# A change to a kernel

A Trainium2 kernel in raw Bass. Each change is traced through the code before it is run; then its result is given, and at the end why.

## The inputs

From the reference program:

~~~python
D_MODEL = 1024
BATCH = 1
SEQ = 512
DEPTH = 1
DEC_BATCH = 8
DEC_SEQ = 4
PAST_LEN = 4096
PAGE_SIZE = 128
CONF_DIM = D_MODEL // 2
CONF_KW = 31
SSM_DINNER = D_MODEL
SSM_HEADDIM = 64
SSM_HEADS = SSM_DINNER // SSM_HEADDIM
SSM_GROUPS = 2
SSM_DSTATE = 128
SSM_KW = 4
SSM_CHUNK = 128
SSM_CONV_DIM = SSM_DINNER + 2 * SSM_GROUPS * SSM_DSTATE
GMLP_DIM = D_MODEL // 2
GMLP_GROUPS = 4
GMLP_CHUNK = 128
D_FF = 2816
FFN_KW = 3
N_BRANCH = 3
EPS = 1e-6
IN_DIM = 2 * CONF_DIM + SSM_DINNER + SSM_CONV_DIM + SSM_HEADS + 2 * GMLP_DIM
kernel_name = "hybrid_conformer_ssd_gmlp_decoder_step"
~~~

The reference program's inputs, by name, type and shape:

~~~text
x_prompt: float32 [1, 512, 1024]
x_sample: float32 [8, 4, 1024]
state_conv_a: float32 [1, 8, 30, 512]
state_ssm: float32 [1, 8, 16, 64, 128]
state_conv_ssm: float32 [1, 8, 3, 1536]
state_conv_ffn: float32 [1, 8, 2, 2816]
norm1_g: float32 [1, 1024]
w_in: float32 [1, 1024, 4624]
w_gate: float32 [1, 1024, 3072]
b_gate: float32 [1, 3072]
conf_conv_w: float32 [1, 31, 512]
conf_conv_b: float32 [1, 512]
conf_ln_g: float32 [1, 512]
conf_ln_b: float32 [1, 512]
conf_w_out: float32 [1, 512, 1024]
ssm_conv_w: float32 [1, 4, 1536]
ssm_conv_b: float32 [1, 1536]
ssm_dt_bias: float32 [1, 16]
ssm_a_log: float32 [1, 16]
ssm_d: float32 [1, 16]
ssm_norm_g: float32 [1, 1024]
ssm_w_out: float32 [1, 1024, 1024]
gmlp_ln_g: float32 [1, 512]
gmlp_ln_b: float32 [1, 512]
gmlp_w_s: float32 [1, 4, 128, 128]
gmlp_b_s: float32 [1, 4, 128]
gmlp_w_out: float32 [1, 512, 1024]
w_o: float32 [1, 1024, 1024]
norm2_g: float32 [1, 1024]
ffn_w_up: float32 [1, 1024, 5632]
ffn_conv_w: float32 [1, 3, 2816]
ffn_conv_b: float32 [1, 2816]
ffn_w_down: float32 [1, 2816, 1024]
final_norm_g: float32 [1024]
~~~

## The kernel

This version passes the check below. Parts that the changes do not touch are left out, as marked.

~~~python
from contextlib import ExitStack
import numpy as np
import concourse.bass as bass
from concourse import mybir
F32 = mybir.dt.float32
F32R = mybir.dt.float32r
ACT = mybir.ActivationFunctionType
ALU = mybir.AluOpType
P = 128
D, SEQ, NB, TS = 1024, 512, 8, 4
SMP = NB * TS
TOK = SEQ + SMP
HALF = TOK // 2
KD = D // P
CONF, CKW = 512, 31
HEADS, HD, STATE, SKW, XBC = 16, 64, 128, 4, 1536
FF, FKW = 2816, 3
NF = FF // P
FFA = 12
FFB = NF - FFA
CH = 128
NCH = SEQ // CH
EPS = 1e-6
SLOTS = 4
WARM = (24, 2, 3, 8)
SAMPLES_AFTER = (0, 0, 0, 1, 1, 2, 2, 2)
H0_BUFS = 4
TAPS_A = (7, 7)
TAPS_V = 6
TAPS_U = (3, 5, 5, 2)
TAPS_X = (5, 4, 5, 2, 3, 2, 2, 3, 3, 3, 1, 0)
TAPS_G2 = 3
GMLP_LOADS = 2 + NB
HEADS_AFTER = (0, 0, 0, 0, 0, 2, 2, 0, 2, 2, 2, 0, 2, 2, 2, 0, 0)
ELEM = KD * P
PHASES = [
# ... lines 37 to 50 left out
    def __init__(self, name, quads, kb, per_block, quad0, pair0):
        self.name, self.quads, self.kb, self.per_block = name, quads, kb, per_block
        self.quad0, self.pair0 = quad0, pair0
        self.pairs_per_quad = 2 // per_block
    def pair(self, i, s):
        if self.per_block == 2:
            return i + self.pair0
        return i * 2 + (self.pair0 + s // 2)
    def acc(self, s):
        return s // 2 if self.per_block == 2 else s % 2
def phases():
    out, q, p = {}, 0, 0
    for name, quads, kb, per_block in PHASES:
        out[name] = Phase(name, quads, kb, per_block, q, p)
        q += quads
        p += quads * (2 // per_block)
    return out
PARAM_BLOCKS = [("norm1_g", KD), ("b_gate", 3 * KD), ("conf_w", 4 * CKW), ("conf_b", 4), ("conf_ln_g", 4),
# ... lines 69 to 75 left out
N_PARAM = _n
def line(k):
    return k - 1 + SEQ + NB * (k - 1 + TS)
def loop(e, lo, hi, body):
    if hi - lo == 1:
        body(lo)
    elif hi > lo:
        with e.Fori(lo, hi) as i:
            body(i)
def wait(e, sem, value):
    if isinstance(value, int) and value <= 0:
        return
    e.wait_ge(sem, value)
def pick(t, j):
    if isinstance(j, int):
        return t[:, j]
    v = t[:, bass.ds(j, 1)]
    names = "abcdef"[:len(v.shape) - 2]
    return v.rearrange(f"p o {' '.join(names)} -> p (o {names[0]}) {' '.join(names[1:])}")
def build(nc, ins, outs):
    ph = phases()
    order = [x[0] for x in PHASES]
    with ExitStack() as ctx:
        def sb(name, shape, dt=F32):
            return ctx.enter_context(nc.sbuf_tensor(name, shape, dt))
        sems = {}
        def sem(name):
            if name not in sems:
                sems[name] = ctx.enter_context(nc.semaphore(name))
            return sems[name]
# ... lines 106 to 131 left out
        with ExitStack() as early:
            part0, part1, part2 = (early.enter_context(nc.sbuf_tensor(f"part{n}", [P, 8 * TOK], F32))
# ... lines 134 to 165 left out
        def param(name, j):
            if isinstance(j, int):
                return params[:, PARAM_AT[name] + j:PARAM_AT[name] + j + 1]
            return params[:, bass.ds(j + PARAM_AT[name], 1)]
        def T(r, n=TOK):
            return temps[:, r, 0:n]
        def head_decay(h):
            return T(2 + h % 4, SEQ)
        dt_rows = temps[0:HEADS, 5, 0:TOK]
        def norm_block(j):
            return T((4, 5, 2, 3)[j % 4])
        accs = ctx.enter_context(nc.psum_tensor("accs", [P, 2, 2, 512], F32))
        misc = ctx.enter_context(nc.psum_tensor("misc", [P, 4, 512], F32))
        stat = misc[:, 0:2, 0:HALF]
        def acc(a):
            return accs[:, a, :, 0:HALF]
        def halves(ap):
            return ap.rearrange("p (h n) -> p h n", h=2)
        def acc_pieces(a):
            return [accs[:, a, 0, 0:HALF], accs[:, a, 1, 0:SEQ - HALF],
                    accs[:, a, 1, SEQ - HALF:HALF].rearrange("p (b t) -> p b t", b=NB)]
        def samples(ln, start, k):
            return ln[:, start:start + NB * (k - 1 + TS)].rearrange("p (b t) -> p b t", b=NB)
        def acc_tails(a, k):
            n = k - 1
            v = accs[:, a, 1, SEQ - HALF - n:HALF - n + TS] if n < TS else None
            return v.rearrange("p (g t) -> p g t", t=TS)[:, :, 0:n]
        def line_pieces(ln, k):
            return [ln[:, k - 1:k - 1 + HALF], ln[:, k - 1 + HALF:k - 1 + SEQ],
                    samples(ln, k - 1 + SEQ, k)[:, :, k - 1:]]
        def conv_pieces(cv, k):
            return [cv[:, 0:HALF], cv[:, HALF:SEQ], samples(cv, SEQ, k)[:, :, k - 1:]]
# ... lines 198 to 218 left out
        def load_quad(sp, p, i):
            for s in range(SLOTS):
                src, j = w_src(p.name, i, s)
                n = p.kb[s] * P
                wait(sp, w_lo[s], i + p.quad0)
                ap = src[j] if isinstance(j, int) else src[bass.ds(j, 1)].rearrange("o p n -> (o p) n")
                sp.dma_start(w_raw[:, s, 0:n], ap).then_inc(w_landed[s], 16)
        def load_phase(sp, name, first=0):
            p = ph[name]
            loop(sp, first, p.quads, lambda i: load_quad(sp, p, i))
        def split_hi(act, p, i, s):
            n = p.kb[s] * P
            act.wait_ge(w_landed[s], i * 16 + (p.quad0 + 1) * 16)
            act.activation(w_split[:, s, 0, 0:n], w_raw[:, s, 0:n], ACT.Copy).then_inc(w_hi[s], 1)
        def split_lo(e, p, i, s):
            n = p.kb[s] * P
            e.wait_ge(w_hi[s], i + (p.quad0 + 1))
            e.tensor_tensor(w_split[:, s, 1, 0:n], w_raw[:, s, 0:n], w_split[:, s, 0, 0:n].bitcast(F32),
                               ALU.subtract).then_inc(w_lo[s], 1)
        def head_groups():
            out, h = [], 0
            for n in HEADS_AFTER:
                out.append(range(h, h + n))
                h += n
            assert h == HEADS
            return out
        def sample_groups():
            out, b = [], 0
            for n in SAMPLES_AFTER:
                out.append(range(b, b + n))
                b += n
            assert b == NB
            return out
# ... lines 252 to 261 left out
        def after(p):
            at = order.index(p.name)
            return (ph[order[at + 1]], 0) if at + 1 < len(order) else None
        def act_phase(act, name, evac, unroll=False, between=None):
            p = ph[name]
            if unroll:
                for i in range(p.quads - 1):
                    act_quad(act, p, i, (p, i + 1), evac, between)
            else:
                loop(act, 0, p.quads - 1, lambda i: act_quad(act, p, i, (p, i + 1), evac, between))
            act_quad(act, p, p.quads - 1, after(p), evac, between)
# ... lines 273 to 291 left out
        def pe_phase(pe, name, rhs, ready=None):
            p = ph[name]
            if ready is not None:
                pe_quad(pe, p, 0, rhs, ready)
            loop(pe, 0 if ready is None else 1, p.quads, lambda i: pe_quad(pe, p, i, rhs))
        def tokens(half):
            return slice(half * HALF, (half + 1) * HALF)
        def h_rhs(s, k, part, half):
            return h_split[:, k, part, tokens(half)]
        def gmlp_at(k):
            return k, 4 + k
        def conf_at(k):
            return 8 + k, 12 + k
        def ssm_at(k):
            return 16 + k, k
        def mixed_at(k):
            return (8 + k, 12 + k) if k < 4 else (k - 4, k)
        def parts_of(at):
            return lambda j: (branch[:, at(j)[0]], branch[:, at(j)[1]])
        def h_parts(j):
            return h_split[:, j, 0], h_split[:, j, 1]
        def nth(name):
            return ("n1", "gl", "cf", "ns", "n2", "nf").index(name) + 1
        def branch_rhs(at):
            return lambda s, k, part, half: branch[:, at(k)[part], tokens(half)]
        def merge_rhs(at):
            return lambda s, k, part, half: (h_rhs if s % 2 == 0 else branch_rhs(at))(s, k, part, half)
        def down_rhs(kb):
            return lambda s, k, part, half: branch[:, 12 * part + kb * (s % 2) + k, tokens(half)]
        def sum_bank(b, g):
            return (0, 3, 1)[(2 * b + g) % 3]
        def decayed(e, b, g):
            hv = h0[b % H0_BUFS][:, g * 512:(g + 1) * 512].rearrange("p (h d) -> p h d", h=8)
            last = T(5, 512).rearrange("p (h i) -> p h i", h=HEADS)[:, g * 8:(g + 1) * 8, TS * b + TS - 1:TS * b + TS]
            return e.tensor_tensor(hv, hv, last.to_broadcast([P, 8, HD]), ALU.mult)
# ... lines 327 to 369 left out
            def load_h0(b):
                sp.dma_start(h0[b % H0_BUFS], ins["state_ssm"][b]).then_inc(sem(f"h0_landed{b % H0_BUFS}"), 16)
# ... lines 372 to 408 left out
                def quad(i, ahead):
                    for r in range(2):
                        work(i, r)
                        if ahead is not None:
                            split_lo(pool, ahead[0], ahead[1], 2 * r)
                            split_lo(pool, ahead[0], ahead[1], 2 * r + 1)
                loop(pool, 0, p.quads - 1, lambda i: quad(i, (p, i + 1)))
                quad(p.quads - 1, after(p))
            def nothing(i, r):
                pass
            def history(hist, f, par, k, conv, taps, done):
                wait(pool, conv, f * taps - taps)
                pool.tensor_copy(samples(temps[:, par], k - 1 + SEQ, k)[:, :, 0:k - 1], pick(hist, f)).then_inc(done, 1)
            def tails(tail, f, par, k, done):
                n = k - 1
                dst = pick(tail, f)
                pool.tensor_copy(dst[:, 0:n], temps[:, par, SEQ:SEQ + n]).then_inc(done, 1)
                pool.tensor_copy(dst[:, n:].rearrange("p (b t) -> p b t", b=NB),
                                 samples(temps[:, par], n + SEQ, k)[:, :, TS:]).then_inc(done, 1)
            pool.memset(eps[:, :], EPS).then_inc(sem("eps_set"), 1)
            pool.memset(temps[0:64, 5, 0:TOK], 0.0).then_inc(sem("rows_zero"), 1)
            pool.memset(line_a[:, :, 0:CKW - 1], 0.0).then_inc(sem("zeros_a"), 1)
            def lo_odd(name, dst):
                for j in range(1, KD, 2):
                    pool.wait_ge(sem(name + "_hi"), j + 1)
                    hi, lo = dst(j)
                    pool.tensor_tensor(lo, norm_block(j), hi.bitcast(F32), ALU.subtract).then_inc(sem(name + "_lo_odd"), 1)
            split_lo(pool, ph["A"], 0, 0)
            split_lo(pool, ph["A"], 0, 1)
            lo_odd("n1", h_parts)
            split_lo(pool, ph["A"], 0, 2)
            split_lo(pool, ph["A"], 0, 3)
            pool.wait_ge(acc_free[1], 4)
            pool.memset(temps[:, 0:2, 0:SKW - 1], 0.0).then_inc(sem("zeros_x"), 1)
            def merge(name):
                p = ph[name]
                def work(i, r):
                    j = i * 2 + r
                    pool.wait_ge(acc_free[0], p.pair(i, 2 * r) + 1)
                    pool.wait_ge(acc_free[1], p.pair(i, 2 * r) + 1)
                    pool.tensor_tensor(T(2), T(r), T(2), ALU.mult).then_inc(sem("gated"), 1)
                    pool.wait_ge(sem("gated"), j + 1)
                    pool.tensor_tensor(pick(mixed, j), pick(mixed, j), T(2), ALU.add).then_inc(sem("merged"), 1)
                pool_phase(name, work)
            for s in range(SLOTS):
                split_lo(pool, ph["G0"], 0, s)
            def decay_states(b):
                if b == 0:
                    pool.wait_ge(sem("s_exp"), 2)
                pool.wait_ge(sem("s_off"), b + 1)
                decayed(pool, b, 0).then_inc(sem("h0_decayed"), 1)
            p = ph["Z"]
            for i in range(p.quads):
                for s in range(SLOTS):
                    q, j = (p, i + 1) if i + 1 < p.quads else after(p)
                    split_lo(pool, q, j, s)
                    for b in sample_groups()[4 * i + s]:
                        decay_states(b)
            pool.wait_ge(sem("stored_h"), 16)
            lo_odd("ssm", parts_of(ssm_at))
            merge("G1")
            pool_phase("WO", nothing)
            lo_odd("n2", h_parts)
            pool.memset(temps[:, 0:2, 0:FKW - 1], 0.0).then_inc(sem("zeros_f"), 1)
            history(hist_f, 0, 0, FKW, sem("f_conv"), FKW, sem("f_hist"))
            history(hist_f, 1, 1, FKW, sem("f_conv"), FKW, sem("f_hist"))
            def up(name, f0):
                p = ph[name]
                def work(i, r):
                    f = i * 2 + (f0 + r)
                    pool.wait_ge(acc_free[0], p.pair(i, 2 * r) + 1)
                    tails(tail_f, f, r, FKW, sem("tail_f"))
                    if not (isinstance(f, int) and f + 2 >= NF):
                        history(hist_f, i * 2 + (f0 + r + 2), r, FKW, sem("f_conv"), FKW, sem("f_hist"))
                pool_phase(name, work)
            up("U1", 0)
            pool_phase("D1", nothing)
            up("U2", FFA)
            pool_phase("D2", nothing)
        @block.scalar
        def _(act):
            def hi_blocks(name, n, src, dst):
                for j in range(n):
                    act.wait_ge(sem(name + "_f32"), j + 1)
                    act.activation(dst(j), src(j), ACT.Copy).then_inc(sem(name + "_hi"), 1)
            def sqrt_table():
                act.activation(rms_scratch[:, 0:1], eps[:, 0:1], ACT.Sqrt)
            def root(name, width):
                act.wait_ge(sem("rms_sum"), nth(name))
                act.activation(rms[:, 0], misc[:, 3, 0:6], ACT.Sqrt, bias=eps[:, 0:1], scale=1.0 / width)\
                    .then_inc(sem("rms_root"), 1)
            act.wait_ge(sem("eps_set"), 1)
            sqrt_table()
            for j in range(KD):
                act.wait_ge(sem(f"x_landed{j}"), 16)
                if j >= 2:
                    act.wait_ge(sem("n1_added"), max(j - 2, 1))
                act.activation(T(j % 2), xbc[:, j], ACT.Square).then_inc(sem("n1_sq"), 1)
            root("n1", D)
            split_hi(act, ph["A"], 0, 0)
            split_hi(act, ph["A"], 0, 1)
            hi_blocks("n1", KD, norm_block, lambda j: h_split[:, j, 0])
            split_hi(act, ph["A"], 0, 2)
            split_hi(act, ph["A"], 0, 3)
            def evac_a(i, s):
                if s % 2 == 0:
                    wait(act, acc_free[1], 2 * i + s // 2 - 1)
                    act.activation(halves(T(s // 2)), acc(0), ACT.Sigmoid).then_inc(acc_free[0], 1)
            act_phase(act, "A", evac_a, unroll=True)
            def evac_vu(i, s):
                a = s % 2
                act.activation(halves((v_sb if i == 0 else u_sb)[:, s]), acc(a), ACT.Gelu_apprx_tanh)\
                    .then_inc(acc_free[a], 1)
            act_phase(act, "VU", evac_vu, unroll=True)
            def to_line(a, r, k):
                for n, (src, dst) in enumerate(zip(acc_pieces(a), line_pieces(temps[:, r], k))):
                    ins_ = act.activation(dst, src, ACT.Copy)
                ins_.then_inc(acc_free[a], 1)
            def silu_x(j):
                cv = temps[:, 2 + j % 2]
                act.wait_ge(sem("x_conv"), (SKW - 1) * (j + 1))
                act.activation(xbc[:, j, 0:SEQ], cv[:, 0:SEQ], ACT.Silu, bias=param("ssm_b", j))
                act.activation(xbc[:, j, SEQ:TOK].rearrange("p (b t) -> p b t", b=NB),
                               conv_pieces(cv, SKW)[2], ACT.Silu, bias=param("ssm_b", j)).then_inc(sem("xbc_done"), 1)
            def evac_x(i, s):
                b = 4 * i + s
                wait(act, sem("x_conv"), (SKW - 1) * (b - 1))
                if b < 2:
                    act.wait_ge(acc_free[1], 4)
                act.activation(tail_x[:, b].rearrange("p (g t) -> p g t", g=NB + 1), acc_tails(s % 2, SKW), ACT.Copy)\
                    .then_inc(sem("tail_x"), 1)
                act.activation(samples(temps[:, s % 2], SKW - 1 + SEQ, SKW)[:, :, 0:SKW - 1], hist_x[:, b], ACT.Copy)
                to_line(s % 2, s % 2, SKW)
                act.wait_ge(acc_free[s % 2], ph["X"].pair(i, s) + 1)
                if b < 2:
                    act.wait_ge(sem("zeros_x"), 1)
                n = line(SKW) - SKW + 1
                act.activation(T(2 + s % 2, n), temps[:, s % 2, 0:n], ACT.Copy, scale=param("ssm_w", b * SKW))\
                    .then_inc(sem("x_first"), 1)
            def beside_x(i, s):
                b = 4 * i + s
                if b >= 1:
                    silu_x(b - 1)
                if b == 1:
                    root("gl", CONF)
                if b == 2:
                    act.wait_ge(sem("dt_sum"), 1)
                    act.activation(dt_rows[:, 0:SEQ], misc[0:HEADS, 2], ACT.Copy)
                    act.activation(dt_rows[:, SEQ:TOK], misc[0:HEADS, 1, 0:SMP], ACT.Copy).then_inc(sem("dt_rows"), 1)
                if b == 5:
                    act.wait_ge(sem("dt_abs"), 1)
                    act.activation(small[:, EXPN], small[:, ABS], ACT.Exp, scale=-1.0).then_inc(sem("dt_exp"), 1)
                    act.activation(bias_rows[:, 1], bias_rows[:, 1], ACT.Exp).then_inc(sem("dt_exp"), 1)
                if b == 6:
                    for c in range(NCH):
                        act.wait_ge(sem("v_turned"), c + 1)
                        act.activation(vnat[:, c], misc[:, c], ACT.Copy).then_inc(sem("vnat"), 1)
                if b == 8:
                    act.wait_ge(sem("v_turned"), NCH + 1)
                    act.activation(vnat[0:SMP, NCH], misc[0:SMP, 0], ACT.Copy).then_inc(sem("vnat"), 1)
                if b >= 10:
                    gmlp_hi(2 * (b - 10))
                    gmlp_hi(2 * (b - 10) + 1)
            def gmlp_hi(g):
                act.wait_ge(sem("gm_f32"), g + 1)
                act.activation(branch[:, gmlp_at(g)[0]], u_sb[:, g], ACT.Copy).then_inc(sem("gm_hi"), 1)
            act.wait_ge(sem("hist_landed"), 32)
            act_phase(act, "X", evac_x, unroll=True, between=beside_x)
            silu_x(11)
            def evac_branch(name, g, n0):
                def evac(i, s):
                    j = i * 2 + s // 2
                    if s % 2 == 0:
                        if g == 2:
                            wait(act, acc_free[1], ph["G2"].pair0 + j - 1 if j >= 2 else 0)
                        else:
                            wait(act, sem("merged"), j + (n0 - 1))
                        act.activation(halves(T(s // 2)), acc(0), ACT.Sigmoid,
                                       bias=param("b_gate", i * 2 + (8 * g + s // 2))).then_inc(acc_free[0], 1)
                    elif g == 1:
                        wait(act, sem("merged"), j + n0)
                        act.activation(halves(T(2)), acc(1), ACT.Copy).then_inc(acc_free[1], 1)
                return evac
            def beside_g2(i, s):
                if (i, s) == (0, 2):
                    act.wait_ge(sem("to_end_arg"), 2)
                    act.activation(small[:, TO_END], small[:, TO_END], ACT.Exp).then_inc(sem("dec_exp"), 1)
                    act.activation(small[:, DECAY, 0:NCH * HEADS], small[:, TOTAL, 0:NCH * HEADS], ACT.Exp)\
                        .then_inc(sem("dec_exp"), 1)
                if (i, s) == (0, 2):
                    act.wait_ge(sem("a_turned"), 1)
                    act.activation(a_split[0:HEADS, 0:SEQ], misc[0:HEADS, 2], ACT.Copy)
                    act.activation(a_split[0:HEADS, SEQ:TOK], misc[0:HEADS, 3, 256:256 + SMP], ACT.Copy)\
                        .then_inc(sem("a_hi"), 1)
                if (i, s) == (2, 0):
                    root("cf", CONF)
                if (i, s) in ((2, 2), (2, 3)):
                    for j in (2 * s - 4, 2 * s - 3):
                        act.wait_ge(sem("cf_scaled"), j + 1)
                        act.wait_ge(sem("stored_a"), 16 * 8)
                        act.activation(ca[:, j], ca[:, j], ACT.Silu, bias=param("conf_ln_b", j))\
                            .then_inc(sem("cf_f32"), 1)
                        act.wait_ge(sem("cf_f32"), j + 1)
                        act.activation(branch[:, conf_at(j)[0]], ca[:, j], ACT.Copy).then_inc(sem("cf_hi"), 1)
                if i == 3:
                    act.wait_ge(sem("cf_lo"), 4)
                    act.wait_ge(sem("xb_turned"), s + 1)
                    act.activation(bnat[:, s], misc[:, 2, 0:2 * STATE], ACT.Copy).then_inc(sem("bnat"), 1)
            act.wait_ge(sem("xbc_done"), 12)
            p = ph["G2"]
            ev = evac_branch("G2", 2, 0)
            for i in range(p.quads):
                act_quad(act, p, i, (p, i + 1) if i + 1 < p.quads else after(p), ev, beside_g2)
            groups = head_groups()
            def beside_g0(i, s):
                for h in groups[4 * i + s]:
                    act.wait_ge(sem("diff"), h + 1)
                    act.activation(head_decay(h), head_decay(h), ACT.Exp).then_inc(sem("pair_decay"), 1)
                    if h >= 4:
                        act.wait_ge(sem("y_head"), h - 3)
                    act.activation(c_dec[h % 4], misc[:, h % 2], ACT.Exp).then_inc(sem("a_exp"), 1)
            ev = evac_branch("G0", 0, 0)
            p = ph["G0"]
            for i in range(p.quads):
                act_quad(act, p, i, (p, i + 1) if i + 1 < p.quads else after(p), ev, beside_g0)
            act.wait_ge(sem("merged"), 8)
            def evac_z(i, s):
                b = 4 * i + s
                wait(act, sem("yz"), b - 1)
                act.activation(halves(T(s % 2)), acc(s % 2), ACT.Silu).then_inc(acc_free[s % 2], 1)
            def beside_z(i, s):
                if (i, s) == (0, 1):
                    act.wait_ge(sem("xb_turned"), NCH + 1)
                    act.activation(b_stack[0:32], misc[0:SMP, 2, 0:2 * STATE], ACT.Copy)
                    act.activation(b_stack[32:64], misc[0:SMP, 2, 0:2 * STATE], ACT.Copy).then_inc(sem("bnat"), 1)
                if (i, s) == (0, 2):
                    act.wait_ge(sem("s_diff"), 1)
                    act.activation(temps[0:SMP, 4, 0:512], temps[0:SMP, 4, 0:512], ACT.Exp).then_inc(sem("s_exp"), 1)
                    act.activation(T(5, 512), misc[:, 0], ACT.Exp).then_inc(sem("s_exp"), 1)
                    act.wait_ge(sem("xw"), NCH + 1)
                    act.activation(xw_stack[0:32], xw_s, ACT.Copy)
                    act.activation(xw_stack[64:96], xw_s, ACT.Copy).then_inc(sem("xw_hi"), 1)
            act_phase(act, "Z", evac_z, unroll=True, between=beside_z)
            sqrt_table()
            root("ns", D)
            hi_blocks("ssm", KD, norm_block, lambda j: branch[:, ssm_at(j)[0]])
            ev = evac_branch("G1", 1, 8)
            p = ph["G1"]
            act_quad(act, p, 0, (p, 1), ev)
            loop(act, 1, 3, lambda i: act_quad(act, p, i, (p, i + 1), ev))
            def merged_hi(blocks):
                for j in blocks:
                    act.wait_ge(sem("merged"), 9 + j)
                    act.activation(branch[:, mixed_at(j)[0]], mixed[:, j], ACT.Copy).then_inc(sem("mx_hi"), 1)
            merged_hi(range(4))
            act_quad(act, p, 3, after(p), ev)
            merged_hi(range(4, KD))
            act_phase(act, "WO", lambda i, s: None, unroll=True)
            sqrt_table()
            root("n2", D)
            hi_blocks("n2", KD, norm_block, lambda j: h_split[:, j, 0])
            def up(name, f0):
                p = ph[name]
                def quad(i, ahead):
                    for r in range(2):
                        f = i * 2 + (f0 + r)
                        s = 2 * r
                        act.wait_ge(acc_full[0], p.pair(i, s) + 1)
                        wait(act, sem("f_conv"), i * (2 * FKW) + FKW * (f0 + r - 1))
                        wait(act, sem("tail_f"), i * 4 + 2 * (f0 + r - 1))
                        to_line(0, r, FKW)
                        split_hi(act, ahead[0], ahead[1], s)
                        act.wait_ge(sem("f_conv"), i * (2 * FKW) + FKW * (f0 + r + 1))
                        act.activation(T(2 + r, SEQ + NB * (FKW - 1 + TS)), T(2 + r, SEQ + NB * (FKW - 1 + TS)),
                                       ACT.Silu, bias=param("ffn_b", f)).then_inc(sem("f_silu"), 1)
                        act.wait_ge(acc_full[1], p.pair(i, s) + 1)
                        split_hi(act, ahead[0], ahead[1], s + 1)
                        act.wait_ge(acc_free[1], p.pair(i, s) + 1)
                        act.activation(pick(branch, i * 2 + r), T(4 + r), ACT.Copy).then_inc(sem("f_hi"), 1)
                if f0 == 0:
                    act.wait_ge(sem("zeros_f"), 1)
                    quad(0, (p, 1))
                    loop(act, 1, p.quads - 1, lambda i: quad(i, (p, i + 1)))
                else:
                    loop(act, 0, p.quads - 1, lambda i: quad(i, (p, i + 1)))
                quad(p.quads - 1, after(p))
            up("U1", 0)
            act_phase(act, "D1", lambda i, s: None)
            up("U2", FFA)
            act_phase(act, "D2", lambda i, s: None)
            sqrt_table()
            root("nf", D)
        @block.tensor
        def _(pe):
            def channel_sum(src, done):
                for half in range(2):
                    mm = pe.matmul(misc[:, half, 0:HALF], ones, src[:, tokens(half)], start=True, stop=True)
                mm.then_inc(done, 1)
            groups = [(h * HALF + o, n) for h in range(2) for o, n in ((0, P), (P, P), (HALF - P, HALF - 2 * P))]
            def token_sum(src):
                for c, (t0, _) in enumerate(groups):
                    mm = pe.matmul(misc[:, 3, c:c + 1], src[:, t0:t0 + P], ones[:, 0:1], start=True, stop=True)
                mm.then_inc(sem("rms_sum"), 1)
            def keep_warm(n):
                for _ in range(n):
                    pe.matmul(misc[:, 2, 0:P], ones, ident, start=True, stop=True)
            def spread_rms(name):
                pe.wait_ge(sem("rms_inverse"), nth(name))
                for c, (t0, n) in enumerate(groups):
                    at = t0 % HALF + P - n
                    mm = pe.matmul(misc[:, c // 3, at:at + n], rms[:, 1, c:c + 1].to_broadcast([P, P]),
                                   ident[:, P - n:P], start=True, stop=True)
                mm.then_inc(sem("rms_spread"), 1)
            def lo_ready(name, slots=(0,)):
                def ready(s, k):
                    if s == slots[0]:
                        pe.wait_ge(sem(name + ("_lo", "_lo_odd")[k % 2]), k // 2 + 1)
                return ready
            def in_order(name, slots):
                def ready(s, k):
                    if s in slots:
                        pe.wait_ge(sem(name), k + 1 + slots[s])
                return ready
            pe.wait_ge(sem("consts_landed"), 16)
            keep_warm(WARM[0])
            pe.wait_ge(sem("n1_added"), KD - 1)
            token_sum(T(2))
            keep_warm(WARM[1])
            spread_rms("n1")
            keep_warm(WARM[2])
            p = ph["A"]
            pe_quad(pe, p, 0, h_rhs, lo_ready("n1"))
            pe_quad(pe, p, 1, h_rhs)
            def turn_dt():
                pe.wait_ge(sem("dt_rows"), 1)
                for c in range(NCH):
                    pe.transpose(misc[:, 2, c * HEADS:(c + 1) * HEADS], dt_rows[:, c * CH:(c + 1) * CH],
                                 ident[0:HEADS, 0:HEADS])
                pe.transpose(misc[0:SMP, 2, NCH * HEADS:(NCH + 1) * HEADS], dt_rows[:, SEQ:TOK],
                             ident[0:HEADS, 0:HEADS]).then_inc(sem("dt_raw"), 1)
            def turn_vn():
                pe.wait_ge(sem("vn_done"), 4)
                for c in range(NCH):
                    if c == 2:
                        pe.wait_ge(sem("dt_read"), 1)
                    for j in range(4):
                        mm = pe.transpose(misc[:, c, j * P:(j + 1) * P], v_sb[:, j, c * CH:(c + 1) * CH], ident)
                    mm.then_inc(sem("v_turned"), 1)
            def turn_vn_samples():
                pe.wait_ge(sem("vnat"), 1)
                for j in range(4):
                    mm = pe.transpose(misc[0:SMP, 0, j * P:(j + 1) * P], v_sb[:, j, SEQ:TOK], ident)
                mm.then_inc(sem("v_turned"), 1)
            def mix_tokens(pieces):
                pe.wait_ge(sem("vnat"), NCH + 1)
                pe.wait_ge(sem("ws_masked"), 2)
                for g in pieces:
                    b0 = 2 * (g % 2)
                    if g >= 2:
                        pe.wait_ge(sem("mix_read"), g - 1)
                    for c in range(NCH):
                        pe.matmul(misc[:, b0, c * CH:(c + 1) * CH], vnat[:, c, g * P:(g + 1) * P], ws_t[:, g],
                                  start=True, stop=True)
                    pe.matmul(misc[:, b0 + 1, 0:SMP], vnat[0:SMP, NCH, g * P:(g + 1) * P], ws_s[:, g],
                              start=True, stop=True).then_inc(sem("mix"), 1)
            n4 = NCH * HEADS
            def cumulate():
                pe.wait_ge(sem("adt"), 1)
                pe.wait_ge(sem("mix_read"), 4)
                pe.matmul(misc[:, 3, 0:n4], tri, small[:, ADT, 0:n4], start=True, stop=True)
                pe.matmul(misc[0:SMP, 3, n4:n4 + HEADS], mask_s[:, 0], small[0:SMP, ADT, n4:n4 + HEADS],
                          start=True, stop=True)
                pe.matmul(misc[:, 3, 80:80 + n4], ones, small[:, ADT, 0:n4], start=True, stop=True)
                pe.matmul(misc[0:SMP, 3, 80 + n4:160], mask_s[:, 1], small[0:SMP, ADT, n4:n4 + HEADS],
                          start=True, stop=True).then_inc(sem("cum"), 1)
            def turn_rows():
                pe.wait_ge(sem("to_end_arg"), 2)
                for c in range(NCH):
                    pe.transpose(misc[0:HEADS, 2, c * CH:(c + 1) * CH], small[:, A_CUM, c * HEADS:(c + 1) * HEADS],
                                 ident)
                pe.transpose(misc[0:HEADS, 3, 256:256 + SMP], small[0:SMP, A_CUM, n4:n4 + HEADS],
                             ident[0:SMP, 0:SMP]).then_inc(sem("a_turned"), 1)
            def turn_xb(c):
                if c == 0:
                    pe.wait_ge(sem("cf_scaled"), 4)
                    pe.wait_ge(sem("a_rows"), 1)
                elif c < NCH:
                    pe.wait_ge(sem("xdt"), 2 * c)
                    pe.wait_ge(sem("bnat"), c)
                rows, cols = (P, slice(c * CH, (c + 1) * CH)) if c < NCH else (SMP, slice(SEQ, TOK))
                for j in range(KD):
                    pe.transpose(misc[0:rows, j // 4, (j % 4) * P:(j % 4 + 1) * P], xbc[:, j, cols], ident)
                for g in range(2):
                    mm = pe.transpose(misc[0:rows, 2, g * P:(g + 1) * P], xbc[:, 8 + g, cols], ident)
                mm.then_inc(sem("xb_turned"), 1)
            def chunk_sum(c):
                if c == 0:
                    pe.wait_ge(sem("xdt"), 2 * NCH)
                    pe.wait_ge(sem("bnat"), NCH)
                pe.wait_ge(sem("xw"), c + 1)
                for g in range(2):
                    b0 = 2 * (c % 2) + g
                    if c >= 2:
                        pe.wait_ge(sem("chunk_state"), 2 * (c - 2) + g + 1)
                    pe.matmul(misc[:, b0], bnat[:, c, g * STATE:(g + 1) * STATE], xw[:, c % 2, g * 512:(g + 1) * 512],
                              start=True, stop=True).then_inc(sem("chunk_sum"), 1)
            def cb_products():
                for g in range(2):
                    pe.wait_ge(sem("chunk_state"), 4 + 1 + g)
                    for c in range(NCH):
                        cols = slice(c * CH, (c + 1) * CH)
                        mm = pe.matmul(misc[:, g, cols], xbc[:, 8 + g, cols], xbc[:, 10 + g, cols],
                                       start=True, stop=True)
                    mm.then_inc(sem("cb"), 1)
            def spread(h):
                if h == 0:
                    pe.wait_ge(sem("cbm"), 2)
                if h >= 2:
                    pe.wait_ge(sem("a_exp"), h - 1)
                pe.matmul(misc[:, h % 2], head_of[0:48, h:h + 1].to_broadcast([48, P]), a_split[0:48, 0:SEQ],
                          start=True, stop=True).then_inc(sem("a_spread"), 1)
            def y_pair(h0):
                b0, pair = 2 + (h0 // 2) % 2, (h0, h0 + 1)
                if h0 == 0:
                    pe.wait_ge(sem("chunk_state"), 2 * NCH)
                if h0 >= 4:
                    pe.wait_ge(sem("y_sum"), h0 // 2 - 1)
                pe.wait_ge(sem("mix_head"), h0 + 2)
                pe.wait_ge(sem("c_decayed"), h0 + 2)
                for c in range(NCH):
                    cols = slice(c * CH, (c + 1) * CH)
                    for h in pair:
                        rows = slice((h % 2) * HD, (h % 2 + 1) * HD)
                        mm = pe.matmul(misc[rows, b0, cols], xdt[:, c, h * HD:(h + 1) * HD],
                                       head_decay(h)[:, cols], start=True, stop=(c == 0))
                    if c:
                        for h in pair:
                            rows = slice((h % 2) * HD, (h % 2 + 1) * HD)
                            mm = pe.matmul(misc[rows, b0, cols], h_chunk[:, c - 1, h * HD:(h + 1) * HD],
                                           c_dec[h % 4][:, cols], start=False, stop=True)
                            if c == NCH - 1:
                                mm.then_inc(sem("y_head"), 1)
            def project_dt():
                pe.wait_ge(sem("dt_w"), 1)
                for k in range(KD):
                    for n, (wp, xp) in enumerate(((0, 0), (0, 1), (1, 0))):
                        for bank, cols in ((2, slice(0, SEQ)), (1, slice(SEQ, TOK))):
                            mm = pe.matmul(misc[0:HEADS, bank, 0:cols.stop - cols.start], w_dt_split[:, wp, k],
                                           h_split[:, k, xp, cols],
                                           start=(k == 0 and n == 0), stop=(k == KD - 1 and n == 2))
                mm.then_inc(sem("dt_sum"), 1)
            def beside_u(s):
                if s == 1:
                    pe.wait_ge(sem("gl_sum"), 1)
                    channel_sum(T(4), sem("gl_mean"))
            pe_quad(pe, ph["VU"], 0, h_rhs)
            pe_quad(pe, ph["VU"], 1, h_rhs, between=beside_u)
            def beside_x(i):
                def between(s):
                    if (i, s) == (0, 0):
                        pe.wait_ge(sem("gl_sq"), 1)
                        token_sum(T(4))
                    if (i, s) == (0, 1):
                        project_dt()
                    if (i, s) == (0, 3):
                        pe.wait_ge(sem("dt_rows"), 1)
                        spread_rms("gl")
                    if (i, s) == (1, 0):
                        turn_dt()
                    if (i, s) == (1, 2):
                        turn_vn()
                    if (i, s) == (2, 0):
                        turn_vn_samples()
                    if i == 2 and s in (1, 2):
                        mix_tokens((0, 1) if s == 1 else (2, 3))
                    if (i, s) == (2, 3):
                        cumulate()
                return between
            for i in range(ph["X"].quads):
                pe_quad(pe, ph["X"], i, h_rhs, between=beside_x(i))
            def beside_g2(i):
                def between(s):
                    if (i, s) == (0, 1):
                        turn_rows()
                    if (i, s) == (1, 2):
                        pe.wait_ge(sem("cf_sum"), 1)
                        channel_sum(T(4), sem("cf_mean"))
                    if (i, s) == (2, 0):
                        pe.wait_ge(sem("a_rows"), 1)
                        pe.wait_ge(sem("cf_sq"), 1)
                        token_sum(T(4))
                    if (i, s) == (2, 1):
                        spread_rms("cf")
                    if i == 3:
                        turn_xb(s)
                return between
            p = ph["G2"]
            rhs = merge_rhs(gmlp_at)
            for i in range(p.quads):
                pe_quad(pe, p, i, rhs, in_order("gm_lo", {1: 0}) if i == 0 else None, beside_g2(i))
            heads = head_groups()
            def beside_g0(i):
                def between(s):
                    if i == 0:
                        chunk_sum(s)
                    if (i, s) == (1, 0):
                        cb_products()
                    k = 4 * i + s
                    for h in heads[k - 2] if k >= 2 else ():
                        if h % 2 == 0:
                            y_pair(h)
                    for h in heads[k]:
                        spread(h)
                return between
            p = ph["G0"]
            rhs = merge_rhs(conf_at)
            for i in range(p.quads):
                pe_quad(pe, p, i, rhs, in_order("cf_lo", {1: 0}) if i == 0 else None, beside_g0(i))
            def turn_samples():
                pe.wait_ge(sem("a_exp"), HEADS)
                pe.wait_ge(sem("y_sum"), 8)
                turn_xb(NCH)
                for g in range(2):
                    mm = pe.matmul(misc[0:SMP, 3, g * SMP:(g + 1) * SMP], xbc[:, 8 + g, SEQ:TOK],
                                   xbc[:, 10 + g, SEQ:TOK], start=True, stop=True)
                mm.then_inc(sem("cb"), 1)
            def spread_samples():
                pe.wait_ge(sem("xdt"), 2 * NCH + 2)
                for h in range(HEADS):
                    mm = pe.matmul(misc[:, 0, h * SMP:(h + 1) * SMP], head_of[0:48, h:h + 1].to_broadcast([48, P]),
                                   a_split[0:48, SEQ:TOK], start=True, stop=True)
                mm.then_inc(sem("s_spread"), 1)
            def y_new_tokens():
                pe.wait_ge(sem("s_mix"), 1)
                pe.wait_ge(sem("b_masked"), 1)
                for h in range(HEADS):
                    rows = slice((h % 2) * HD, (h % 2 + 1) * HD)
                    mm = pe.matmul(misc[rows, 2, 256 + (h // 2) * SMP:256 + (h // 2 + 1) * SMP], xdt_s[:, h * HD:(h + 1) * HD],
                                   temps[0:SMP, 4, h * SMP:(h + 1) * SMP], start=True, stop=True)
                mm.then_inc(sem("s_diag"), 1)
            def sample_state(b):
                if b == 0:
                    pe.wait_ge(sem("cbm"), 3)
                    pe.wait_ge(sem("xw_split"), 1)
                pe.wait_ge(sem(f"h0_landed{b % H0_BUFS}"), 16 * (b // H0_BUFS + 1))
                for j in range(KD):
                    g = j // 4
                    mm = pe.matmul(misc[:, 2, j * SMP + TS * b:j * SMP + TS * b + TS],
                                   h0[b % H0_BUFS][:, j * P:(j + 1) * P],
                                   xbc[:, 10 + g, SEQ + TS * b:SEQ + TS * b + TS], start=True, stop=True)
                mm.then_inc(sem("s_off"), 1)
                pe.wait_ge(sem("b_masked"), b + 1)
                for g in range(2):
                    if 2 * b + g >= 3:
                        pe.wait_ge(sem("h0_new"), 2 * b + g - 2)
                    else:
                        pe.wait_ge(sem("s_exp"), 2)
                    pe.matmul(misc[:, sum_bank(b, g)], b_alone[:, b % 2, g * STATE:(g + 1) * STATE],
                              xw_stack[:, g * 512:(g + 1) * 512],
                              start=True, stop=True).then_inc(sem("s_sum"), 1)
            def beside_z(i):
                def between(s):
                    if (i, s) == (0, 0):
                        for h in heads[14]:
                            if h % 2 == 0:
                                y_pair(h)
                    if (i, s) == (0, 1):
                        turn_samples()
                    if (i, s) == (0, 2):
                        spread_samples()
                    if (i, s) == (0, 3):
                        y_new_tokens()
                    for b in sample_groups()[4 * i + s]:
                        sample_state(b)
                return between
            for i in range(ph["Z"].quads):
                pe_quad(pe, ph["Z"], i, h_rhs, between=beside_z(i))
            def norm_ssm(s):
                if s == 0:
                    pe.wait_ge(sem("yz_sq"), 1)
                    token_sum(T(2))
                    keep_warm(WARM[1])
                    spread_rms("ns")
                    keep_warm(WARM[2])
            pe_quad(pe, ph["G1"], 0, merge_rhs(ssm_at), lo_ready("ssm", (1,)), norm_ssm)
            loop(pe, 1, ph["G1"].quads, lambda i: pe_quad(pe, ph["G1"], i, merge_rhs(ssm_at)))
            pe_phase(pe, "WO", branch_rhs(mixed_at), in_order("mx_lo", {0: 0}))
            keep_warm(WARM[3])
            pe.wait_ge(sem("x2_sq"), 1)
            token_sum(T(5))
            keep_warm(WARM[1])
            spread_rms("n2")
            keep_warm(WARM[2])
            pe_phase(pe, "U1", h_rhs, lo_ready("n2"))
            pe_phase(pe, "D1", down_rhs(FFA // 2), in_order("f_lo", {0: 0, 1: FFA // 2}))
            pe_phase(pe, "U2", h_rhs)
            pe_phase(pe, "D2", down_rhs(FFB // 2), in_order("f_lo", {0: FFA, 1: FFA + FFB // 2}))
            keep_warm(WARM[3])
            pe.wait_ge(sem("x3_sq"), 1)
            token_sum(T(5))
            keep_warm(WARM[1])
            spread_rms("nf")
        @block.vector
        def _(dve):
            chained = [0]
            def link(ins_):
                chained[0] += 1
                ins_.then_inc(sem("dve_chain"), 1)
                dve.wait_ge(sem("dve_chain"), chained[0])
            def operand(name, n, produce, tmp, lo):
                for j in range(n + 1):
                    if j < n:
                        if j >= 4:
                            dve.wait_ge(sem(name + ("_lo", "_lo_odd")[j % 2]), j // 2 - 1)
                        produce(j).then_inc(sem(name + "_f32"), 1)
                    if j % 2:
                        i = j - 1
                        dve.wait_ge(sem(name + "_hi"), i + 1)
                        hi, dst = lo(i)
                        dve.tensor_tensor(dst, tmp(i), hi.bitcast(F32), ALU.subtract).then_inc(sem(name + "_lo"), 1)
            def inverse(name):
                dve.wait_ge(sem("rms_root"), nth(name))
                dve.reciprocal(rms[:, 1], rms[:, 0]).then_inc(sem("rms_inverse"), 1)
            def rstd(name):
                inverse(name)
                dve.wait_ge(sem("rms_spread"), nth(name))
# ... lines 1035 to 1043 left out
            def scaled(name):
                return lambda j: dve.scalar_tensor_tensor(out=halves(norm_block(j)), in0=halves(xbc[:, j]),
                                                          scalar=param(name, j), in1=stat, op0=ALU.mult, op1=ALU.mult)
# ... lines 1047 to 1052 left out
            def lo(name, i, s):
                split_lo(dve, ph[name], i, s)
            order_next = {"A": ("VU", 0), "VU": ("X", 0), "X": ("G2", 0)}
            def lo_ahead(name, i, s):
                if i + 1 < ph[name].quads:
                    lo(name, i + 1, s)
                else:
                    lo(*order_next[name], s)
# ... lines 1061 to 1116 left out
            def mask_mixes():
                dve.wait_ge(sem("gmlp_landed"), 16 * GMLP_LOADS)
                dve.tensor_tensor(ws_t, ws_t, tri.unsqueeze(1).to_broadcast([P, 4, CH]), ALU.mult)\
                    .then_inc(sem("ws_masked"), 1)
                dve.tensor_tensor(ws_s, ws_s, mask_s[:, 0].unsqueeze(1).to_broadcast([SMP, 4, SMP]), ALU.mult)\
                    .then_inc(sem("ws_masked"), 1)
# ... lines 1123 to 1134 left out
            def four_sum(src, done):
                link(dve.tensor_tensor(T(4), src[:, 0], src[:, 1], ALU.add))
                link(dve.tensor_tensor(T(4), T(4), src[:, 2], ALU.add))
                dve.tensor_tensor(T(4), T(4), src[:, 3], ALU.add).then_inc(done, 1)
# ... lines 1139 to 1151 left out
            def scale(src, name, gain, done):
                dve.wait_ge(sem("rms_spread"), nth(name))
                for j in range(4):
                    dve.scalar_tensor_tensor(out=halves(src[:, j]), in0=halves(src[:, j]), scalar=param(gain, j),
                                             in1=stat, op0=ALU.mult, op1=ALU.mult).then_inc(done, 1)
            def sm(q):
                return small[:, q]
            def by_head(ap):
                return ap.rearrange("p (c h) -> p c h", h=HEADS)
# ... lines 1161 to 1193 left out
            def gmlp_lo(g):
                dve.wait_ge(sem("gm_hi"), g + 1)
                dve.tensor_tensor(branch[:, gmlp_at(g)[1]], u_sb[:, g], branch[:, gmlp_at(g)[0]].bitcast(F32),
                                  ALU.subtract).then_inc(sem("gm_lo"), 1)
# ... lines 1198 to 1223 left out
            def split_rows():
                dve.wait_ge(sem("a_hi"), 1)
                dve.tensor_tensor(a_split[32:48, 0:SEQ], misc[0:HEADS, 2], a_split[0:HEADS, 0:SEQ].bitcast(F32),
                                  ALU.subtract)
                dve.tensor_tensor(a_split[32:48, SEQ:TOK], misc[0:HEADS, 3, 256:256 + SMP],
                                  a_split[0:HEADS, SEQ:TOK].bitcast(F32),
                                  ALU.subtract).then_inc(sem("a_rows"), 1)
# ... lines 1231 to 1270 left out
            def merge_first(j):
                p = ph["G2"]
                dve.wait_ge(acc_free[0], p.pair0 + j + 1)
                dve.wait_ge(acc_full[1], p.pair0 + j + 1)
                if j == 0:
                    dve.wait_ge(sem("v_turned"), NCH + 1)
                    dve.wait_ge(sem("stored_v"), 16)
                dve.tensor_tensor(halves(mixed[:, j]), acc(1), halves(T(j % 2)), ALU.mult).then_inc(acc_free[1], 1)
            def g2_slot(i, s):
                if s % 2:
                    merge_first(2 * i + s // 2)
                if i + 1 < ph["G2"].quads:
                    lo("G2", i + 1, s)
# ... lines 1284 to 1305 left out
            def conf_lo(j):
                dve.wait_ge(sem("cf_hi"), j + 1)
                dve.tensor_tensor(branch[:, conf_at(j)[1]], ca[:, j], branch[:, conf_at(j)[0]].bitcast(F32),
                                  ALU.subtract).then_inc(sem("cf_lo"), 1)
# ... lines 1310 to 1323 left out
            def x_to_end(c):
                dve.wait_ge(sem("xdt"), 2 * (c + 1))
                if 2 <= c < NCH:
                    dve.wait_ge(sem("chunk_sum"), 2 * (c - 1))
                rows, dst, src = (P, xw[:, c % 2], xdt[:, c]) if c < NCH else (SMP, xw_s, xdt_s)
                dve.tensor_tensor(dst.rearrange("p (h d) -> p h d", h=HEADS), src.rearrange("p (h d) -> p h d", h=HEADS),
                                  small[0:rows, TO_END, c * HEADS:(c + 1) * HEADS].unsqueeze(2)
                                  .to_broadcast([rows, HEADS, HD]), ALU.mult).then_inc(sem("xw"), 1)
# ... lines 1332 to 1351 left out
            def merge_second(j):
                p = ph["G0"]
                dve.wait_ge(acc_free[0], p.pair0 + j + 1)
                dve.wait_ge(acc_full[1], p.pair0 + j + 1)
                dve.tensor_tensor(halves(T(j % 2)), acc(1), halves(T(j % 2)), ALU.mult).then_inc(acc_free[1], 1)
                dve.wait_ge(acc_free[1], p.pair0 + j + 1)
                dve.tensor_tensor(mixed[:, j], mixed[:, j], T(j % 2), ALU.add).then_inc(sem("merged"), 1)
            def g0_slot(k):
                i, s = divmod(k, SLOTS)
                if s % 2:
                    merge_second(2 * i + s // 2)
                lo(*(("G0", i + 1) if i + 1 < ph["G0"].quads else ("Z", 0)), s)
# ... lines 1364 to 1374 left out
            def diffs(h):
                dve.wait_ge(sem("a_spread"), h + 1)
                if h >= 4:
                    dve.wait_ge(sem("y_head"), h - 3)
                for c in range(NCH):
                    cols = slice(c * CH, (c + 1) * CH)
                    ins_ = dve.tensor_scalar(head_decay(h)[:, cols], misc[:, h % 2, cols],
                                             small[:, A_CUM, c * HEADS + h:c * HEADS + h + 1], 0.0,
                                             ALU.subtract, ALU.min)
                ins_.then_inc(sem("diff"), 1)
            def mix_head(h):
                dve.wait_ge(sem("pair_decay"), h + 1)
                dve.tensor_tensor(head_decay(h), head_decay(h), cbm[:, h // 8], ALU.mult).then_inc(sem("mix_head"), 1)
                dve.wait_ge(sem("a_exp"), h + 1)
                dve.tensor_tensor(c_dec[h % 4], c_dec[h % 4], xbc[:, 10 + h // 8, 0:SEQ], ALU.mult)\
                    .then_inc(sem("c_decayed"), 1)
            def y_sum(j):
                dve.wait_ge(sem("y_head"), 2 * j + 2)
                dve.scalar_tensor_tensor(out=xbc[:, j, 0:SEQ], in0=xbc[:, j, 0:SEQ], scalar=param("ssm_d", j),
                                         in1=misc[:, 2 + j % 2], op0=ALU.mult, op1=ALU.add)\
                    .then_inc(sem("y_sum"), 1)
            def y_sums(k):
                for h in head_groups()[k - 2]:
                    if h % 2:
                        y_sum(h // 2)
# ... lines 1400 to 1417 left out
            def b_masked(b):
                dve.tensor_scalar(b_alone[:, b % 2], b_stack[:, :].bitcast(F32), sample_of[:, b:b + 1], None, ALU.mult)\
                    .then_inc(sem("b_masked"), 1)
# ... lines 1421 to 1569 left out
def tiles(w, rows=None):
    k, n = w.shape
    return np.ascontiguousarray(w.reshape(k // P, P, n // P, P).transpose(2, 1, 0, 3).reshape(n // P, P, k))
def channels(a):
    lead = a.shape[:-1]
    v = a.reshape(*lead, a.shape[-1] // P, P)
    return np.ascontiguousarray(np.moveaxis(np.moveaxis(v, -1, 0), -1, 1))
def kernel(**inputs):
# ... lines 1578 to 1588 left out
    def halves_of(w):
        t = tiles(w)
        return np.ascontiguousarray(t.reshape(KD, P, 2, w.shape[0] // 2).transpose(0, 2, 1, 3)
                                    .reshape(2 * KD, P, w.shape[0] // 2))
# ... lines 1593 to 1636 left out
    ins = {k: nc.dram_tensor(f"in_{k}", v.shape, F32, kind="ExternalInput").ap() for k, v in arrays.items()}
    outs = {k: nc.dram_tensor(f"out_{k}", v, F32, kind="ExternalOutput").ap() for k, v in shapes.items()}
# ... lines 1639 to 1641 left out
    def rows(t):
        v = np.moveaxis(np.moveaxis(t, 0, -1), 0, -2)
        return v.reshape(*v.shape[:-2], -1)
# ... lines 1645 to 1647 left out
    def state(t):
        return t.reshape(*t.shape[:-2], STATE, HEADS, HD).transpose(0, 2, 3, 1)
# ... lines 1650 to 1658 left out
~~~

## The check

Each version is built for the chip and then run in the instruction-level simulator with its race detector on. The run must end, and the outputs must be finite and agree with the reference within bounds. A version can fail by a data race, a semaphore race, a deadlock, NaN or inf, wrong values, a read of memory that it has not written, or a refusal by the build. The simulator fills memory that was never written with NaN and refuses most reads of bytes that still belong to an earlier tile. The race detector takes semaphore waits and drains, with what follows from them, as order. Queue order serves between TensorE's matmuls and transposes, except in the row-tile case below; on another engine it does not order a compute instruction's write after an earlier compute instruction's read, whatever the distance. It also counts as data races, when nothing orders them, two engines on one PSUM bank and 32-partition quadrant, reads included; two matmuls from different row tiles of one tiling mode into one bank and quadrant; and two Pool instructions in which different Q7 cores both read or both write the same 16 partitions, the cores being counted from each operand's start partition. A wait on an engine's compute instruction covers its earlier compute instructions. Most reads of SBUF or PSUM bytes last written under another tensor's name are refused, padding included.

## Change 1, to the kernel above

~~~diff
--- before.py
+++ after.py
@@ -623,10 +623,11 @@
             def beside_g0(i, s):
                 for h in groups[4 * i + s]:
                     act.wait_ge(sem("diff"), h + 1)
-                    act.activation(head_decay(h), head_decay(h), ACT.Exp).then_inc(sem("pair_decay"), 1)
                     if h >= 4:
                         act.wait_ge(sem("y_head"), h - 3)
                     act.activation(c_dec[h % 4], misc[:, h % 2], ACT.Exp).then_inc(sem("a_exp"), 1)
+                for h in groups[4 * i + s]:
+                    act.activation(head_decay(h), head_decay(h), ACT.Exp).then_inc(sem("pair_decay"), 1)
             ev = evac_branch("G0", 0, 0)
             p = ph["G0"]
             for i in range(p.quads):
~~~

### Trace

1. The single hunk, in `beside_g0` on ScalarE: the in-place Exp of `head_decay(h)` with its `pair_decay` increment leaves its place directly after the `diff` wait and moves to a second loop, after both `c_dec` Exps of the group. It touches `head_decay(h)` = `T(2 + h % 4, SEQ)`, `c_dec[h % 4]`, PSUM `misc[:, h % 2]`, and the semaphores `diff`, `y_head`, `a_exp`, `pair_decay`. No shapes or allocations change.

2. Groups. `HEADS_AFTER` gives pairs at k = 5 (0,1), 6 (2,3), 8 (4,5), 9, 10, 12, 13 (12,13), 14 (14,15). The old order for k = 5 was: wait diff≥1, decay0, cdec0, wait diff≥2, decay1, cdec1. The new order is: wait diff≥1, cdec0, wait diff≥2, cdec1, decay0, decay1. Each semaphore still receives its increments from ScalarE in ascending h, 16 in total, so `pair_decay ≥ h+1` and `a_exp ≥ h+1` keep their meaning.

3. Is the moved Exp still ordered after its writer? `diffs(h)` writes `head_decay(h)` and increments `diff` on its last chunk. Both `diff` waits of the group stand earlier on the ScalarE queue than either moved Exp: k = 5 waits 1 and 2, k = 9 (heads 6,7) waits 7 and 8, k = 14 waits 15 and 16. The earlier reader of the same temp, `y_pair` for head h−4, is covered because `diffs` waits on `y_head ≥ h-3` before incrementing `diff`. The later readers, `mix_head` and `y_pair`, still wait on `pair_decay` and `mix_head`.

4. Does cdec(h) collide in PSUM with `diffs(h)`, which reads the same bank? `act.wait_ge(sem("diff"), h + 1)` still precedes cdec(h). `diffs(h+1)` reads the other bank. `diffs(h+2)` follows `a_spread ≥ h+3`, and `spread(h+2)` waits `a_exp ≥ h+1`. The bank accesses remain serialised.

5. Can it deadlock? decay(h), h even, now also needs `diff ≥ h+2` and `y_head ≥ h-2`. The danger is a VectorE order diffs(h), mix_head(h), diffs(h+1): `mix_head(h)` would block on `pair_decay` while ScalarE blocks on `diff`. The VectorE lines that call `diffs` and `mix_head` (1400 to 1417) are left out, and so are `act_quad` and `pe_quad`. The printed waits on `y_head`: for h = 4, `y_head ≥ 2` comes from `y_pair(0)`, which needs mix_head 0,1, hence decay 0,1, issued in an earlier group. For h = 14, `y_head ≥ 12` comes from `y_pair(10)`, issued at k = 14 before `spread(14)`. `diff ≥ h+2` needs `spread(h+1)`, which waits `a_exp ≥ h`, from the previous group. No printed cycle exists.

6. Which orders were implied through `a_exp`? In the old code decay(h) preceded cdec(h), so a wait `a_exp ≥ h+1` covered decay(h). That cover is gone. Waiters on `a_exp`: `mix_head` has its own `pair_decay` wait; `spread` writes only PSUM; `turn_samples` waits `a_exp ≥ 16` and `y_sum ≥ 8`. `y_sum ≥ 8` follows `y_head ≥ 16`, `y_pair(14)`, `mix_head ≥ 16`, `pair_decay ≥ 16`. Later users of temps 4 and 5 that follow `turn_samples` therefore still follow decay 14 and 15.

7. Do the ScalarE neighbours conflict? cdec(h+1) writes `c_dec`, decay(h) and decay(h+1) touch different rows of `temps` (2,3 at k = 5; 4,5 at k = 14). The G0 evacuation writes `T(s // 2)`, rows 0 and 1; `evac_z` writes rows 0 and 1 as well. In `beside_z` at (0,2) ScalarE rewrites `temps[0:SMP, 4]` after `s_diff` and `T(5, 512)`. PE places `spread_samples` after `turn_samples`, and the producer of `s_diff` is in `sample_decays`, left out. These writes came after decay 14 and 15 in the old order too, and PE matmuls in `y_pair(14)` read the same rows later than those Exps, so any ordering against those matmuls also covers the Exps.

8. Do waits go missing or values change? No wait is removed. The `y_head` wait still guards the `c_dec[h % 4]` write after `y_pair`'s read; the VectorE access in `mix_head(h-4)` precedes it through `c_decayed`. Each Exp reads the same data once; operands and engine are unchanged.

9. Forecast. No printed line yields a race, a semaphore ambiguity or a wrong value. The riskiest access is the delayed in-place Exp on `head_decay(h)`, closed by `act.wait_ge(sem("diff"), h + 1)` in the first loop and by `dve.wait_ge(sem("pair_decay"), h + 1)` in `mix_head`. The remaining risk is the deadlock of step 5, possible only if the unprinted VectorE loop places `mix_head(h)` before `diffs(h+1)`. On the printed lines the version is expected to pass.

Verdict before the run: it passes the check (chance of passing: 72 in 100).

### Result

The version passed the check. It also gave the right result on a Trainium2 chip.

## Why change 1 passed

A near version failed with a data race:

~~~text
PsumBankConflict: PSUM bank conflict (core 0): Activation READ(misc) and the earlier DVE READ(misc) both use PSUM bank 4, partitions 0-31, and nothing orders them: the earlier instruction is DVE instruction #403 and engine Activation is only synchronized with DVE instructions through #398.
[cut]
~~~

From that version to this one:

~~~diff
--- before.py
+++ after.py
@@ -623,10 +623,9 @@
             def beside_g0(i, s):
                 for h in groups[4 * i + s]:
-                    act.wait_ge(sem("a_spread"), h + 1)
+                    act.wait_ge(sem("diff"), h + 1)
                     if h >= 4:
                         act.wait_ge(sem("y_head"), h - 3)
                     act.activation(c_dec[h % 4], misc[:, h % 2], ACT.Exp).then_inc(sem("a_exp"), 1)
                 for h in groups[4 * i + s]:
-                    act.wait_ge(sem("diff"), h + 1)
                     act.activation(head_decay(h), head_decay(h), ACT.Exp).then_inc(sem("pair_decay"), 1)
             ev = evac_branch("G0", 0, 0)
@@ -828,5 +827,4 @@
                 if h >= 2:
                     pe.wait_ge(sem("a_exp"), h - 1)
-                    pe.wait_ge(sem("diff"), h - 1)
                 pe.matmul(misc[:, h % 2], head_of[0:48, h:h + 1].to_broadcast([48, P]), a_split[0:48, 0:SEQ],
                           start=True, stop=True).then_inc(sem("a_spread"), 1)
~~~

The move is safe because `act.wait_ge(sem("diff"), h + 1)` stays in the first loop, ahead of the Exp that reads `misc[:, h % 2]` into `c_dec`. `diffs(h)` on VectorE reads the same bank in four `tensor_scalar` instructions and increments `diff` on the last. ScalarE therefore reads the bank only after VectorE has finished with it. Both `diff` waits of a pair also precede both moved Exps on `head_decay`, and `mix_head` still waits on `pair_decay`.

The near version waits on `a_spread` at that point and moves the `diff` wait to the second loop. `diffs(h)` starts on the same `a_spread` value, so both engines are released onto one bank together. The message names only `misc` and bank 4. With the four banks of `accs` placed first, bank 4 is `misc[:, 0]`, so the pair is likely the `c_dec` Exp and `diffs` of an even head.

The deciding rule is that two engines may not use one PSUM bank and quadrant unordered, even when both only read. The message states it, and the Trainium skill, "PSUM — Partial Sum Buffer", agrees: reads against reads raise `PSUM_COLLISION` and mostly return wrong data. No chip result is given for the near version.

The trace in hindsight. The forecast was right. Step 4 decided it: it tested the `c_dec` Exp against `diffs(h)` on the shared bank and closed it with the `diff` wait. Step 9 named that line, but for the `head_decay` Exp rather than the PSUM read that the near version shows to be exposed. Step 5 could not see the left-out VectorE lines and left open where the calls stand. The completed run settles that doubt: no `mix_head(h)` blocks `diffs(h+1)`. Step 7 rested partly on the left-out producer of `s_diff`; the race detector reported nothing there.

To carry over. When ScalarE instructions that share one wait are reordered or split into two loops, check that the wait still precedes every instruction it guards. That includes a PSUM read of a bank that VectorE also only reads.
